# A change to a kernel

A Trainium2 kernel in raw Bass. Each change is traced through the code before it is run; then its result is given, and at the end why.

## The inputs

From the reference program:

~~~python
D_MODEL = 1024
BATCH = 1
SEQ = 256
DEPTH = 1
MEM_LEN = 256
DIFF_HEADS = 4
DIFF_HEAD_DIM = 64
DIFF_WIDTH = DIFF_HEADS * 2 * DIFF_HEAD_DIM
MOBA_HEADS = 8
MOBA_HEAD_DIM = 64
MOBA_WIDTH = MOBA_HEADS * MOBA_HEAD_DIM
MIX_WIDTH = DIFF_WIDTH + MOBA_WIDTH
MOBA_BLOCK = 256
MOBA_TOPK = 3
Q_BLOCK = 128
ROPE_THETA = 500000.0
ROT_DIM = 64 // 4
MEM_HEADS = 4
MEM_HEAD_DIM = D_MODEL // MEM_HEADS
N_EXPERTS = 32
TOP_K = 4
D_FF = D_MODEL
SWIGLU_ALPHA = 1.702
SWIGLU_LIMIT = 7.0
LN_EPS = 1e-5
RMS_EPS = 1e-5
DEEPNORM_ALPHA = (2.0 * DEPTH) ** 0.25
DEEPNORM_BETA = (8.0 * DEPTH) ** -0.25
kernel_name = "hybrid_diffattn_moba_memxattn_moe_deepnorm"
~~~

The reference program's inputs, by name, type and shape:

~~~text
x: float32 [1, 256, 1024]
mem: float32 [1, 256, 1024]
w_in: float32 [1, 1024, 3072]
diff_lambda_q1: float32 [1, 64]
diff_lambda_k1: float32 [1, 64]
diff_lambda_q2: float32 [1, 64]
diff_lambda_k2: float32 [1, 64]
diff_subln_g: float32 [1, 128]
w_mix_out: float32 [1, 1024, 1024]
ln1_g: float32 [1, 1024]
ln1_b: float32 [1, 1024]
mem_ln_g: float32 [1024]
mem_ln_b: float32 [1024]
w_mem_q: float32 [1, 1024, 1024]
w_mem_kv: float32 [1, 1024, 2048]
w_mem_o: float32 [1, 1024, 1024]
ln2_g: float32 [1, 1024]
ln2_b: float32 [1, 1024]
w_router: float32 [1, 1024, 32]
b_router: float32 [1, 32]
w_mlp1: float32 [1, 32, 1024, 2048]
b_mlp1: float32 [1, 32, 2048]
w_mlp2: float32 [1, 32, 1024, 1024]
b_mlp2: float32 [1, 32, 1024]
ln3_g: float32 [1, 1024]
ln3_b: float32 [1, 1024]
~~~

## The kernel

This version passes the check below. Parts that the changes do not touch are left out, as marked.

~~~python
from contextlib import ExitStack
import math
import numpy as np
import concourse.bass as bass
from concourse import mybir
F32 = mybir.dt.float32
F32R = mybir.dt.float32r
BF16 = mybir.dt.bfloat16
I32 = mybir.dt.int32
ALU = mybir.AluOpType
ACT = mybir.ActivationFunctionType
AX = mybir.AxisListType
ds = bass.ds
P = 128
D = 1024
S = 256
NT = S // P
KC = D // P
# ... lines 19 to 26 left out
E = 32
# ... lines 28 to 32 left out
EPS = 1e-5
ALPHA = 2.0 ** 0.25
LAMBDA_INIT = 0.2
BIG = 1e30
PIECES = 6
UP_PIECES = 4
NSLOT = 2 * PIECES
PLACE = [0, 2, 4, 6, 8, 12, 10, 14, 18, 16, 20, 22]
EARLY = {12: [0], 33: [1], 38: [2], 42: [3], 57: [4]}
UNITS = 4
RAW = 8
SPLIT = 6
BY_TILE = [(t, q) for t in range(NT) for q in range(2)]
# ... lines 46 to 52 stand in the diff
    row, col = np.arange(P)[:, None], np.arange(P)[None, :]
    c[:, C_ID:C_ID + P] = row == col
    causal = np.where(col <= row, 0.0, -BIG)
    c[:, C_MASK:C_MASK + P] = causal
    c[:, C_MASK + 2 * P:C_MASK + 3 * P] = causal
    c[:, C_TRI:C_TRI + P] = row < col
    c[:, C_IOTA:C_IOTA + SLOTS] = np.arange(SLOTS) + 1
    c[:, C_HOT:C_HOT + E + 1] = (row % E) == (np.arange(E + 1) % E)
    inv = (np.float32(500000.0) ** (-np.arange(0, 2 * ROT, 2, dtype=np.float32) / np.float32(2 * ROT))).astype(np.float32)
    ang = np.arange(S, dtype=np.float32)[:, None] * inv[None, :]
    for t in range(NT):
        c[:, C_COS + ROT * t:C_COS + ROT * (t + 1)] = np.cos(ang[P * t:P * (t + 1)])
# ... lines 65 to 105 stand in the diff
def decoder_layer(nc, a):
    plan, bank_jobs = plan_banks()
    w_dram = {"in": a["w_in"][0], "kv": a["w_mem_kv"][0], "out": a["w_mix_out"][0],
              "q": a["w_mem_q"][0], "o": a["w_mem_o"][0]}
    with ExitStack() as ctx:
        def sb(name, shape, dt=F32):
            return ctx.enter_context(nc.sbuf_tensor(name, shape, dt))
        def sem(name):
            return ctx.enter_context(nc.semaphore(name))
        banks = [ctx.enter_context(nc.psum_tensor(f"bank{i}", [P, 512], F32)) for i in range(8)]
        live = sb("live", [P, 6144])
        live_at = nc.sbuf_base - 4 * 6144
        scores = live[:, 0:2 * GROUP * SEG].rearrange("p (a b c) -> p a b c", a=2, b=GROUP)
        kmT = live[:, 0:KC * S].rearrange("p (c n) -> p c n", c=KC)
        qmT = live[:, KC * S:2 * KC * S].rearrange("p (c n) -> p c n", c=KC)
        pm = live[:, 4096:6144].rearrange("p (h t n) -> p h t n", h=MEM_HEADS, t=NT)
        left_o = nc.alloc_sbuf_tensor_at("left_o", [P, 2, KC, S], F32R, offset=live_at)
        rT = live[:, 4096:6144].rearrange("p (c n) -> p c n", c=KC)
        rest = live[:, 4096:6144].rearrange("p (t n) -> p t n", t=NT)
        h_parts = live[:, 0:3072].bitcast(BF16).rearrange("p (t j n) -> p t j n", t=NT, j=3)
        x_e = live[:, 3072:3584].rearrange("p (c n) -> p c n", c=KC)
# ... lines 127 to 156 left out
        qT = at_place("qT", [P, 4, S], F32, 4)
        kT = at_place("kT", [P, 4, S], F32, 4, 4096)
        v = at_place("v", [P, NT, D], F32, 6)
        aT = at_place("aT", [P, GROUP, SEG], F32, 7)
        left_m = at_place("left_m", [P, 2, KC, S], F32R, 8)
        mem_o = at_place("mem_o", [P, NT, D], F32, 10)
        bias_f = at_place("bias_f", [96, 2 * FF], F32, 10)
        vm = at_place("vm", [P, NT, D], F32, 11)
        left = at_place("left", [P, 2, KC, S], F32R, 12)
# ... lines 166 to 173 left out
        def in_place(name, shape, dt, place):
# ... lines 175 to 177 left out
            assert at + size <= 8192
# ... lines 179 to 184 left out
        router_in_rows = in_place("router_in_rows", [P, KC, E], F32, 5)
        router_b = in_place("router_b", [P, KC, E], F32, 5)
        cols2 = in_place("cols2", [P, 2, KC], F32, 5)
# ... lines 188 to 192 left out
        router_g = in_place("router_g", [P, KC, E], F32, 23)
        folded = in_place("folded", [P, 2, E], F32, 23)
        b_router = in_place("b_router", [P, E], F32, 23)
        lg = in_place("lg", [P, NT, E], F32, 23)
# ... lines 197 to 219 left out
        var_ready, rstd_ready, ln_ready = sem("var_ready"), sem("rstd_ready"), sem("ln_ready")
# ... lines 221 to 241 left out
        def bank_for(pe, *name):
            b, n = plan[name]
            if n:
                pe.wait_ge(drained[b], n)
            return banks[b]
        def filled_by(*name):
            return filled[plan[name][0]]
        def drained_by(*name):
            return drained[plan[name][0]]
        def wait_filled(eng, *name):
            b, n = plan[name]
            eng.wait_ge(filled[b], n + 1)
            return banks[b]
        def wait_drained(eng, *name):
# ... lines 256 to 262 stand in the diff
            if q < UNITS - 1:
                eng.wait_ge(unit_used, (UNITS - 1) * blk + q + 1)
            else:
                wait_filled(eng, *last_job[blk])
        def expert_src(e, k):
            if k < UP_PIECES:
                r = 2 * P * k
                return a["w_mlp1"][0, ds(e, 1), r:r + 2 * P, :].rearrange("a (p c) n -> p (a c n)", c=2)
            r = 4 * P * (k - UP_PIECES)
            return a["w_mlp2"][0, ds(e, 1), r:r + 4 * P, :].rearrange("a (p c) n -> p (a c n)", c=4)
        def slot(k):
            return ring[:, PLACE[k]:PLACE[k] + 2, :].rearrange("p a n -> p (a n)")
# ... lines 275 to 279 left out
        def _(sp):
            def load_unit(u):
                tensor, cb = BLOCKS[u // UNITS]
                q = u % UNITS
                src = w_dram[tensor][256 * q:256 * (q + 1), 512 * cb:512 * (cb + 1)]
# ... lines 285 to 298 left out
            for t in range(NT):
                sp.dma_start(mem_o[:, t, :], a["mem"][0, P * t:P * (t + 1), :]).then_inc(mem_in[t], 16)
# ... lines 301 to 303 left out
            for i, name in enumerate(("diff_lambda_q1", "diff_lambda_q2", "diff_lambda_k1", "diff_lambda_k2")):
# ... lines 305 to 311 left out
            for i, name in enumerate(("ln2_g", "ln2_b")):
# ... lines 313 to 315 left out
            def free_slot(at):
                if at == 1:
                    wait_filled(sp, "Tmk", 1)
                elif at == 2:
                    wait_filled(sp, "S", 15)
                    wait_drained(sp, "S", 15)
# ... lines 322 to 325 left out
                elif at == 3:
                    wait_filled(sp, "PV", 11)
                elif at == 4:
                    wait_filled(sp, "kmT", 1, 3)
                elif at == 5:
                    wait_filled(sp, "qmT", 1, 3)
                elif at == 6:
                    wait_filled(sp, "PM", 3)
# ... lines 334 to 340 left out
                elif at == 10:
                    wait_unit_used(sp, 63)
                    sp.wait_ge(ln_ready, 12)
# ... lines 344 to 352 left out
            def wait_piece_used(before, k):
                if k == UP_PIECES - 1:
                    sp.wait_ge(up_done, before + 1)
                elif k == PIECES - 1:
                    sp.wait_ge(down_done, before + 1)
                else:
                    sp.wait_ge(pieces_used, before * (PIECES - 2) + (k + 1 if k < UP_PIECES else k))
# ... lines 360 to 363 left out
            for u in range(RAW, UNITS * len(BLOCKS)):
                wait_unit_used(sp, u - RAW)
                load_unit(u)
                if u == 33:
                    sp.wait_ge(ln_ready, 4)
                    load_gains(a["ln1_g"], a["ln1_b"])
                if u == 42:
                    wait_filled(sp, "oT", 1, 1)
                    for i in range(3):
                        sp.dma_start(bias_f[E * i:E * (i + 1), :], a["b_mlp1"][0]).then_inc(bias_in, 16)
                if u == 56:
                    sp.wait_ge(ln_ready, 8)
# ... lines 376 to 378 left out
            def load_expert(e, before, parity, pieces=range(PIECES)):
                for k in pieces:
                    wait_piece_used(before, k)
# ... lines 382 to 390 left out
            sweeps = sp.value_load(sweeps_i[0:1, 0:1], min_val=1, max_val=S // SLOTS)
# ... lines 392 to 397 left out
            for i, name in enumerate(("ln3_g", "ln3_b")):
                sp.dma_start(last_gb[:, i, :], row(a[name])).then_inc(last_gb_in, 16)
            for t in range(NT):
                for q in range(2):
                    sp.wait_ge(ln_ready, 12 + 2 * t + q + 1)
# ... lines 403 to 423 left out
        def _(pe):
            def turn_rows(name, src, t, q):
                b = bank_for(pe, name, t, q)
                for j in range(4):
                    c = 4 * q + j
                    last = pe.transpose(b[:, P * j:P * (j + 1)], src[:, t, P * c:P * (c + 1)], ident)
                last.then_inc(filled_by(name, t, q), 1)
            def turned_rows(name):
                def before(c):
                    if c % 4 == 0:
                        for t in range(NT):
                            wait_drained(pe, name, t, c // 4)
                return before
# ... lines 437 to 442 left out
            def project_rows(blk, act_, names, before=None, by_tile=False, between=None):
                b = [bank_for(pe, *names[t]) for t in range(NT)]
                for tiles in ([[0], [1]] if by_tile else [[0, 1]]):
                    for c in range(KC):
                        u = UNITS * blk + c // 2
                        if tiles[0] == 0:
                            if c % 2 == 0:
                                pe.wait_ge(low_ready, u + 1)
                            if before:
                                before(c)
                        if tiles[0] and between:
                            between(c)
                        for t in tiles:
                            mm = three_passes(b[t][:, :], [act_[:, part, c, P * t:P * (t + 1)] for part in range(2)],
                                              weights(u, c, slice(0, 512)), c == 0, c == KC - 1)
                            if c == KC - 1:
# ... lines 459 to 467 stand in the diff
                    if before:
                        before(c)
                    for j in range(4):
                        mm = three_passes(b[j][:, 0:S], weights(u, c, slice(P * j, P * (j + 1))),
                                          [act_[:, part, c, :] for part in range(2)], c == 0, c == KC - 1)
                        if c == KC - 1:
                            mm.then_inc(filled_by(name, cb, j), 1)
                    if c % 2 and c < KC - 1:
                        mm.then_inc(unit_used, 1)
            def turn_heads(kind, index):
                pe.wait_ge(roped, index + 1)
                for t in range(NT):
                    b = bank_for(pe, "T" + kind, t)
                    for j in range(4):
                        last = pe.transpose(b[:, P * j:P * (j + 1)], qk_raw[:, t, index % 2, P * j:P * (j + 1)], ident)
                    last.then_inc(filled_by("T" + kind, t), 1)
            def score_pair(m):
                b = [bank_for(pe, "S", m + i) for i in range(2)]
                rows = [slice(HD * i, HD * (i + 1)) for i in range(2)]
                j = m % 8 // 2
                for i in range(2):
                    pe.matmul(b[i][:, P:SEG], qT[rows[i], j, P:S], kT[rows[i], j, :], start=True, stop=True)
                for i in range(2):
                    pe.matmul(b[i][:, 0:P], qT[rows[i], j, 0:P], kT[rows[i], j, 0:P], start=True, stop=True)\
                        .then_inc(filled_by("S", m + i), 1)
            def probs_at(j):
                return (j // 2, 2 * (j % 2)) if j < 4 else (2 + (j - 4) // 4, (j - 4) % 4)
            def turn_probs(j):
# ... lines 496 to 500 left out
                b = bank_for(pe, "TA", j)
                for n in range(3):
                    last = pe.transpose(b[:, P * n:P * (n + 1)], scores[:, g % 2, i, P * n:P * (n + 1)], ident)
                last.then_inc(filled_by("TA", j), 1)
            def weigh(j):
                wait_drained(pe, "TA", j)
                b = bank_for(pe, "PV", j)
                w = P if j < 4 else HD
                col = P * j if j < 4 else 512 + HD * (j - 4)
                at = aT[:, j % GROUP, :]
                pe.matmul(b[:, 0:w], at[:, 0:P], v[:, 0, col:col + w], start=True, stop=True)
                pe.matmul(b[:, P:P + w], at[:, P:2 * P], v[:, 0, col:col + w], start=True, stop=False)
                pe.matmul(b[:, P:P + w], at[:, 2 * P:3 * P], v[:, 1, col:col + w], start=False, stop=True)\
                    .then_inc(filled_by("PV", j), 1)
            def turn_x(q):
                for t in range(NT):
                    pe.wait_ge(x_in[2 * q + t], 16)
                    turn_rows("xT", h, t, q)
            def other_half_of_x(c):
                if c == 2:
                    turn_x(1)
                turned_rows("xT")(c)
# ... lines 523 to 544 stand in the diff
            for t in range(NT):
                wait_drained(pe, "dv", t)
            turn_probs(0)
            for j in range(4):
                if j < 3:
                    turn_probs(j + 1)
                weigh(j)
            turn_heads("mq", 2)
            turn_heads("mk", 3)
            project_rows(6, left_m, (("vm", 0, 0), ("vm", 0, 1)), turned_rows("memT"))
            for k in ("Tmq", "Tmk"):
                for t in range(NT):
                    wait_drained(pe, k, t)
            for m in range(8, 16, 2):
                score_pair(m)
            project_rows(7, left_m, (("vm", 1, 0), ("vm", 1, 1)))
            for t in range(NT):
                wait_drained(pe, "mv", t)
            turn_probs(4)
            pe.wait_ge(o_ready, 1)
            for t in range(NT):
                turn_rows("oT", mem_o, t, 0)
            for j in range(4, 12):
# ... lines 568 to 584 stand in the diff
                for mt in range(2):
                    for t in range(NT):
                        n = 2 * mt + t
                        last = pe.transpose(b[:, P * n:P * (n + 1)], pm[:, hd, t, P * mt:P * (mt + 1)], ident)
                last.then_inc(filled_by("TP", hd), 1)
            def weigh_mem(hd):
                wait_drained(pe, "TP", hd)
                b = bank_for(pe, "PM", hd)
                for i in range(2):
                    c = 2 * hd + i
                    for mt in range(2):
                        mm = pe.matmul(b[:, S * i:S * (i + 1)], vm[:, mt, P * c:P * (c + 1)], pm[:, hd, mt, :],
                                       start=(mt == 0), stop=(mt == 1))
                mm.then_inc(filled_by("PM", hd), 1)
            for cb in range(2):
                project_cols(12 + cb, left, "qmT", cb, turned_rows("h1T") if cb == 0 else None)
                if cb == 1:
                    turn_mem_probs(0)
                    turn_mem_probs(1)
                for j in range(4):
                    wait_drained(pe, "kmT", cb, j)
                    wait_drained(pe, "qmT", cb, j)
                for hd in (2 * cb, 2 * cb + 1):
                    b = bank_for(pe, "MS", hd)
                    for t in range(NT):
                        for i in range(2):
                            mm = pe.matmul(b[:, S * t:S * (t + 1)], qmT[:, 2 * hd + i, P * t:P * (t + 1)],
                                           kmT[:, 2 * hd + i, :], start=(i == 0), stop=(i == 1))
                    mm.then_inc(filled_by("MS", hd), 1)
            for cb in range(2):
                for t in range(NT):
                    wait_drained(pe, "vm", cb, t)
# ... lines 617 to 622 left out
            def mem_outputs(c):
                if c % 2 == 0:
                    wait_drained(pe, "PM", c // 2)
            project_rows(14, left_o, (("mo", 0, 0), ("mo", 0, 1)), mem_outputs)
            def turn_sums(t, q):
                wait_drained(pe, "mo", q, t)
                turn_rows("rT", h, t, q)
# ... lines 630 to 635 left out
            def logits(t, chunks):
                b = bank_for(pe, "lg", t)
                for c in chunks:
                    if c % 4 == 0:
                        wait_drained(pe, "rT", t, c // 4)
                    mm = pe.matmul(b[:, 0:E], rT[:, c, P * t:P * (t + 1)], router_g[:, c, :],
                                   start=(c == 0), stop=(c == KC - 1))
                if chunks[-1] == KC - 1:
                    mm.then_inc(filled_by("lg", t), 1)
# ... lines 645 to 655 left out
            project_rows(15, left_o, (("mo", 1, 0), ("mo", 1, 1)), by_tile=True, between=between)
            logits(0, range(0, 2))
            turn_sums(1, 1)
            logits(0, range(2, KC))
            logits(1, range(KC))
            b = bank_for(pe, "rank", 0)
            pe.wait_ge(mask_ready, 1)
            pe.matmul(b[:, 0:E], tri_b[:, :], mask_b[:, 0, :], start=True, stop=True).then_inc(filled_by("rank", 0), 1)
            pe.wait_ge(drained[3], bank_jobs[3])
            pe.wait_ge(first_ready, 1)
            pe.wait_ge(ln_ready, 10)
            gather_first(0, 0)
            b = bank_for(pe, "rank", 1)
# ... lines 669 to 672 left out
            pe.matmul(b[:, E:2 * E], ones_b[:, :], mask_b[:, 1, :], start=False, stop=True)\
                .then_inc(filled_by("rank", 1), 1)
# ... lines 675 to 677 left out
            pe.wait_ge(ln_ready, 11)
            gather_first(1, 0).then_inc(first_half, 1)
            pe.wait_ge(ln_ready, 12)
# ... lines 681 to 685 left out
            def gather():
                for c in range(KC):
# ... lines 688 to 714 left out
            def exchange(now, before):
                pe.wait_ge(pick_w_ready, now)
                if before is not None:
                    pe.wait_ge(y_ready, before)
# ... lines 719 to 721 left out
                if before is not None:
                    pe.wait_ge(back_ready, before)
# ... lines 724 to 727 left out
            def serve(now, before, piece, first=False, gather_early=False):
# ... lines 729 to 737 left out
                for k in range(KC):
# ... lines 739 to 742 left out
                    for n in range(2):
                        for g in range(2):
                            col = 2048 * (k % 2) + 1024 * g + 512 * n
                            mm = pe.matmul(up[n][64 * g:64 * g + SLOTS, :], x_e[:, k, :],
                                           slot(at)[:, col:col + 512], start=False, stop=(k == KC - 1))
                    if k % 2:
                        mm.then_inc(pieces_used if k < KC - 1 else up_done, 1)
# ... lines 750 to 756 left out
                exchange(now, before)
# ... lines 758 to 784 left out
            with pe.Fori(1, E // 2 - 1) as i:
                for parity in range(2):
                    before = pe.snap(2 * i + parity)
                    serve(pe.snap(before + 1), before, piece_of(parity, pe.snap(16 * i + 16)))
# ... lines 789 to 791 left out
            sweeps = pe.value_load(sweeps_i[0:1, 0:1], min_val=1, max_val=S // SLOTS)
            with pe.If(sweeps > 1):
                with pe.Fori(1, sweeps) as s:
                    with pe.Fori(0, E // 2) as i:
                        for parity in range(2):
                            before = pe.snap(s * E + 2 * i + parity)
                            serve(pe.snap(before + 1), before,
# ... lines 799 to 804 left out
        def _(act):
# ... lines 806 to 813 left out
            def copy_rows(name, dst, tiles):
                for t, q in tiles:
# ... lines 816 to 819 left out
            def split(count):
                for _ in range(count):
                    u = units[0]
                    units[0] += 1
                    act.wait_ge(unit_in[u % RAW], 16 * (u // RAW + 1))
                    if u >= SPLIT:
                        wait_unit_used(act, u - SPLIT)
                    act.activation(w_high[:, (u + 2) % SPLIT], w_raw[:, u % RAW], ACT.Copy).then_inc(high_ready, 1)
            def split_rows(name, dst, tiles):
                for t, q in tiles:
                    b = wait_filled(act, name, t, q)
                    act.activation(dst[:, 0, 4 * q:4 * q + 4, P * t:P * (t + 1)],
                                   b[:, :].rearrange("p (c n) -> p c n", c=4), ACT.Copy).then_inc(left_high, 1)
# ... lines 833 to 849 left out
            def copy_probs(j):
                b = wait_filled(act, "TA", j)
                if j >= GROUP:
                    wait_filled(act, "PV", j - GROUP)
                act.activation(aT[:, j % GROUP, :], b[:, 0:SEG], ACT.Copy).then_inc(drained_by("TA", j), 1)
# ... lines 855 to 857 left out
            def copy_cols(name, cb, dst):
                for j in range(4):
                    b = wait_filled(act, name, cb, j)
                    act.activation(dst[:, 4 * cb + j, :], b[:, 0:S], ACT.Copy).then_inc(drained_by(name, cb, j), 1)
            def split_pair(hd):
                b = wait_filled(act, "PM", hd)
                act.activation(left_o[:, 0, 2 * hd:2 * hd + 2, :], b[:, :].rearrange("p (c n) -> p c n", c=2), ACT.Copy)\
                    .then_inc(left_high, 1)
            split_rows("xT", left, BY_HALF[0:NT])
            split(2)
            split_rows("xT", left, BY_HALF[NT:])
            split(6)
            copy_raw(0, "dq")
            split(4)
            copy_raw(1, "dk")
            act.wait_ge(lam_sums, 1)
            act.activation(lam[:, 2:4], lam[:, 0:2], ACT.Exp).then_inc(lam_exp, 1)
            split(4)
            for t in range(NT):
                copy_to(v[:, t, 0:512], "dv", t)
            copy_heads("dq")
            copy_heads("dk")
            split_rows("memT", left_m, BY_TILE)
            exps(0)
            split(4)
            exps(1)
            copy_raw(0, "mq")
            split(4)
            copy_raw(1, "mk")
            split(4)
            for t in range(NT):
                copy_to(v[:, t, 512:1024], "mv", t)
            for j in range(4):
                copy_probs(j)
            copy_heads("mq")
            copy_heads("mk")
            for j in range(4):
                wait_drained(act, "PV", j)
                for t in range(NT):
                    if j or t:
                        act.wait_ge(squared, 2 * j + t)
                    act.activation(square[:, :], mem_o[:, t, P * j:P * (j + 1)], ACT.Square,
                                   accum_out=rms[:, 0, 4 * t + j:4 * t + j + 1]).then_inc(squared, 1)
            split(4)
            def copy_vm(cb):
                for t in range(NT):
                    copy_to(vm[:, t, 512 * cb:512 * (cb + 1)], "vm", cb, t)
            def mem_exps(hd):
                b = wait_filled(act, "MS", hd)
                act.wait_ge(mem_max, hd + 1)
                for t in range(NT):
                    last = act.activation(pm[:, hd, t, :], b[:, S * t:S * (t + 1)], ACT.Exp,
                                          bias=mem_s[:, 1, hd, t:t + 1], scale=MEM_SCALE,
                                          accum_out=mem_s[:, 2, hd, t:t + 1])
                last.then_inc(drained_by("MS", hd), 1)
            copy_vm(0)
            exps(2)
# ... lines 915 to 931 stand in the diff
            bias_part(1)
            split(4)
            copy_cols("qmT", 0, qmT)
            bias_part(2)
            mem_exps(0)
            mem_exps(1)
            split(4)
            copy_cols("qmT", 1, qmT)
            def copy_mem_probs(hd):
                copy_to(pm[:, hd, :, :].rearrange("p t n -> p (t n)"), "TP", hd)
            copy_mem_probs(0)
            copy_mem_probs(1)
            mem_exps(2)
            mem_exps(3)
            split_pair(0)
# ... lines 947 to 951 left out
            split(4)
            assert units[0] == UNITS * len(BLOCKS)
            copy_rows("rT", rT, [(0, 0), (1, 0), (0, 1), (1, 1)])
            def h_part(part, t):
                if part:
                    act.wait_ge(rest_ready[t], part)
                else:
                    act.wait_ge(ln_ready, 8 + 2 * (t + 1))
                    wait_filled(act, "mo", 1, 1)
                act.activation(h_parts[:, t, part, :], rest[:, t, :] if part else h[:, t, :], ACT.Copy)\
                    .then_inc(part_ready[t], 1)
            def take_tokens(q=None):
                chunks = slice(0, KC) if q is None else slice(4 * q, 4 * q + 4)
                act.activation(x_e[:, chunks, :], banks[7 if q else 3][:, :].rearrange("p (c n) -> p c n", c=KC)[:, chunks, :], ACT.Copy)\
# ... lines 966 to 972 left out
            for t in range(NT):
                last = act.activation(route[:, 2, t, :], lg[:, t, :], ACT.Exp, bias=small[:, t:t + 1], scale=1.0)
# ... lines 975 to 978 left out
            act.activation(wtT, banks[2][0:E, 0:S], ACT.Copy).then_inc(wtT_ready, 1)
# ... lines 980 to 983 left out
            sweeps = act.value_load(sweeps_i[0:1, 0:1], min_val=1, max_val=S // SLOTS)
# ... lines 985 to 997 left out
        def _(dve):
# ... lines 999 to 1003 left out
            def copy_rows(name, dst, tiles):
                for t, q in tiles:
# ... lines 1006 to 1009 left out
            def split(count):
                for _ in range(count):
                    u = units[0]
                    units[0] += 1
                    dve.wait_ge(high_ready, u + 1)
                    dve.tensor_tensor(w_low[:, u % RAW], w_raw[:, u % RAW], w_high[:, (u + 2) % SPLIT].bitcast(F32),
                                      ALU.subtract).then_inc(low_ready, 1)
# ... lines 1017 to 1020 left out
            def split_rows(name, dst, tiles):
                for t, q in tiles:
                    b = wait_filled(dve, name, t, q)
                    at = (slice(4 * q, 4 * q + 4), slice(P * t, P * (t + 1)))
                    low_part(dst[:, 1, at[0], at[1]], b[:, :].rearrange("p (c n) -> p c n", c=4),
                             dst[:, 0, at[0], at[1]], name, t, q)
# ... lines 1027 to 1031 left out
            def apply_norm(n, x, src, gb=gb):
                halves = [slice(0, 512), slice(512, D)]
                for q in range(2):
# ... lines 1035 to 1038 left out
                    dve.scalar_tensor_tensor(out=x[:, halves[q]], in0=x[:, halves[q]], scalar=ln_s[:, n, 1:2],
                                             in1=gb[:, 1, halves[q]], op0=ALU.mult, op1=ALU.add).then_inc(ln_ready, 1)
            def centre(t, q):
                x = h[:, t, 512 * q:512 * (q + 1)]
                wait_filled(dve, "rT", t, q)
                step(dve.scalar_tensor_tensor(out=x, in0=x, scalar=mv_ln[:, 4 + t, 0:1], in1=gb[:, 0, 512 * q:512 * (q + 1)],
                                              op0=ALU.subtract, op1=ALU.mult))
            def stretch(t, q):
                x = h[:, t, 512 * q:512 * (q + 1)]
                dve.wait_ge(rstd_ready, 4 + t + 1)
                dve.scalar_tensor_tensor(out=x, in0=x, scalar=ln_s[:, 4 + t, 1:2], in1=gb[:, 1, 512 * q:512 * (q + 1)],
                                         op0=ALU.mult, op1=ALU.add).then_inc(ln_ready, 1)
            def token_logits(t):
                b = wait_filled(dve, "lg", t)
                dve.scalar_tensor_tensor(out=lg[:, t, :], in0=folded[:, 0, :], scalar=small[:, 6 + t:7 + t], in1=b[:, 0:E],
                                         op0=ALU.mult, op1=ALU.add).then_inc(drained_by("lg", t), 1)
                wait_drained(dve, "lg", t)
                dve.wait_ge(rstd_ready, 4 + t + 1)
                step(dve.scalar_tensor_tensor(out=lg[:, t, :], in0=lg[:, t, :], scalar=ln_s[:, 4 + t, 1:2],
                                              in1=folded[:, 1, :], op0=ALU.mult, op1=ALU.add))
                step(dve.max(best[:, t, :], lg[:, t, :]))
                dve.tensor_scalar(small[:, t:t + 1], best[:, t, 0:1], -1.0, None, ALU.mult).then_inc(best_ready, 1)
                step(dve.memset(best[:, t, TOPK:8], 3e38))
                step(dve.match_replace(route[:, 0, t, :], best[:, t, :], lg[:, t, :], -BIG))
                dve.tensor_tensor(mask_b[:, t, :], route[:, 0, t, :], lg[:, t, :], ALU.not_equal).then_inc(mask_ready, 1)
                dve.tensor_tensor(route[:, 1, t, :], route[:, 0, t, :], lg[:, t, :], ALU.not_equal).then_inc(mask_ready, 1)
            def place(t):
                b = wait_filled(dve, "rank", t)
# ... lines 1067 to 1069 left out
                if t == 0:
                    ins.then_inc(drained_by("rank", 0), 1)
                    wait_drained(dve, "rank", 0)
# ... lines 1073 to 1076 left out
            def residual(name, cb, t):
                b = wait_filled(dve, name, cb, t)
                x = h[:, t, 512 * cb:512 * (cb + 1)]
                dve.scalar_tensor_tensor(out=x, in0=x, scalar=ALPHA, in1=b[:, :], op0=ALU.mult, op1=ALU.add)\
                    .then_inc(drained_by(name, cb, t), 1)
# ... lines 1082 to 1108 left out
            def mask_group(g):
                if g >= 2:
                    wait_filled(dve, "TA", 2 * (g - 2) + 1)
                for i in range(GROUP):
                    m = GROUP * g + i
                    b = wait_filled(dve, "S", m)
                    dve.tensor_tensor(scores[:, g % 2, i, :], b[:, 0:SEG], mask, ALU.add).then_inc(drained_by("S", m), 1)
                wait_drained(dve, "S", GROUP * g + GROUP - 1)
                dve.tensor_reduce(top_max[:, g, 0, :], scores[:, g % 2, :, 0:P], AX.X, ALU.max)
                step(dve.tensor_reduce(top_max[:, g, 1, :], scores[:, g % 2, :, P:SEG], AX.X, ALU.max))
                dve.tensor_scalar(top_max[:, g], top_max[:, g], -SCALE, None, ALU.mult).then_inc(max_ready, 1)
# ... lines 1120 to 1136 left out
            split_rows("xT", left, BY_HALF[0:NT])
            split(2)
            split_rows("xT", left, BY_HALF[NT:])
            split(3)
            for t in range(NT):
                dve.wait_ge(mem_in[t], 16)
                for q in range(2):
                    last = half_stats(t, q, mem_o[:, t, 512 * q:512 * (q + 1)])
                step(last)
                variance(t)
            split(3)
# ... lines 1148 to 1156 left out
            gains = [cols2[:, i, :].rearrange("p (c a) -> p c a", a=1).broadcast_to([P, KC, E]) for i in range(2)]
            dve.tensor_tensor(router_g[:, :, :], router_in_rows[:, :, :], gains[0], ALU.mult)
            step(dve.tensor_tensor(router_b[:, :, :], router_in_rows[:, :, :], gains[1], ALU.mult))
            dve.tensor_reduce(router_sums[:, 0, :], router_g[:, :, :].rearrange("p c e -> p e c"), AX.X, ALU.add)
            step(dve.tensor_reduce(router_sums[:, 1, :], router_b[:, :, :].rearrange("p c e -> p e c"), AX.X, ALU.add))
            dve.memset(router_b[:, 0:P // E, :], 1.0).then_inc(sums_ready, 1)
            split(4)
            dve.wait_ge(const_in, 16)
            rope(0, "dq")
            dve.wait_ge(gb_in, 32)
            for t in range(NT):
                apply_norm(t, mem_o[:, t, :], [mem_o[:, t, 0:512], mem_o[:, t, 512:1024]])
            dve.wait_ge(lam_exp, 1)
# ... lines 1170 to 1184 stand in the diff
            mix_group(1)
            split(2)
            rope(2, "mq")
            rope(3, "mk")
            split(4)
            for j in range(4):
                b = wait_filled(dve, "PV", j)
                dve.tensor_copy(mem_o[:, :, P * j:P * (j + 1)], b[:, 0:2 * P].rearrange("p (t n) -> p t n", t=NT))\
                    .then_inc(drained_by("PV", j), 1)
            dve.wait_ge(squared, 8)
            dve.tensor_scalar(rms[:, 1, :], rms[:, 0, :], 1.0 / P, EPS, ALU.mult, ALU.add).then_inc(rms_var, 1)
            dve.wait_ge(rms_rstd, 1)
            for t in range(NT):
                for j in range(4):
                    o = mem_o[:, t, P * j:P * (j + 1)]
# ... lines 1200 to 1202 left out
            split(4)
            mask_group(2)
            mask_group(3)
            split(2)
            split_rows("oT", left, BY_HALF[0:NT])
            invert(2)
            invert(3)
            for j in range(8):
                b = wait_filled(dve, "PV", 4 + j)
                for t in range(NT):
                    last = dve.tensor_scalar(mem_o[:, t, 512 + HD * j:512 + HD * (j + 1)], b[:, P * t:P * t + HD],
                                             recips[:, 2 + j // 4, t, j % 4:j % 4 + 1], None, ALU.mult)
                last.then_inc(drained_by("PV", 4 + j), 1)
                if j in (1, 2):
                    split(1)
            wait_drained(dve, "PV", 11)
            dve.memset(small[:, 8:16], 0.0).then_inc(o_ready, 1)
# ... lines 1220 to 1230 stand in the diff
                rows = slice(0, 64 - E * i)
                dve.tensor_tensor(bias_f[rows, :], bias_f[rows, :], bias_parts[rows, :], ALU.subtract)\
                    .then_inc(bias_rest, 1)
            split(4)
            bias_left(0)
            split(4)
            bias_left(1)
            def mem_softmax(heads):
                for hd in heads:
                    b = wait_filled(dve, "MS", hd)
                    step(dve.tensor_reduce(mem_s[:, 0, hd, :], b[:, :].rearrange("p (t n) -> p t n", t=NT), AX.X, ALU.max))
                    dve.tensor_scalar(mem_s[:, 1, hd, :], mem_s[:, 0, hd, :], -MEM_SCALE, None, ALU.mult)\
                        .then_inc(mem_max, 1)
                for hd in heads:
                    wait_drained(dve, "MS", hd)
# ... lines 1246 to 1250 left out
            split(4)
            mem_softmax((2, 3))
            for hd in range(MEM_HEADS):
                b = wait_filled(dve, "PM", hd)
                low_part(left_o[:, 1, 2 * hd:2 * hd + 2, :], b[:, :].rearrange("p (c n) -> p c n", c=2),
                         left_o[:, 0, 2 * hd:2 * hd + 2, :], "PM", hd)
            split(4)
# ... lines 1258 to 1272 left out
            first_halves(4, "mo")
            dve.wait_ge(gb_in, 96)
            for t in range(NT):
                residual("mo", 1, t)
                wait_drained(dve, "mo", 1, t)
# ... lines 1278 to 1294 left out
            b = wait_filled(dve, "rank", 1)
            dve.tensor_reduce(small[:, 8:9], b[:, E:2 * E], AX.X, ALU.max).then_inc(drained_by("rank", 1), 1)
            wait_drained(dve, "rank", 1)
# ... lines 1298 to 1321 left out
            sweeps = dve.value_load(sweeps_i[0:1, 0:1], min_val=1, max_val=S // SLOTS)
            with dve.Fori(0, sweeps) as s:
                with dve.Fori(0, E) as e:
# ... lines 1325 to 1329 left out
                    for n in range(2):
                        hid = banks[n][:, :].rearrange("p (j c) -> p j c", c=2)
                        last = dve.tensor_scalar(glu[:, S * n:S * (n + 1)], hid[:, :, 0], LIMIT, None, ALU.min)
                    last.then_inc(glu_ready, 1)
                    for n in range(2):
                        hid = banks[n][:, :].rearrange("p (j c) -> p j c", c=2)
                        last = dve.tensor_scalar(lin[:, S * n:S * (n + 1)], hid[:, :, 1], LIMIT, -LIMIT, ALU.min, ALU.max)
# ... lines 1337 to 1345 left out
                    dve.tensor_copy(back[:, :, :], banks[2][:, 0:S].rearrange("p (t n) -> p t n", t=NT))\
# ... lines 1347 to 1364 left out
def kernel(**inputs):
# ... lines 1366 to 1369 left out
    for name in _INS:
        x = np.ascontiguousarray(inputs[name])
        if name == "w_router":
            x = np.ascontiguousarray(x[0].reshape(KC, P, E).transpose(1, 0, 2))
        arrays[f"in_{name}"] = x
        args[name] = nc.dram_tensor(f"in_{name}", x.shape, mybir.dt.from_np(x.dtype), kind="ExternalInput").ap()
    for name in ("ln2_g", "ln2_b"):
        cols = np.ascontiguousarray(np.asarray(inputs[name])[0].reshape(KC, P).T)
# ... lines 1378 to 1382 left out
    args["out"] = nc.dram_tensor("out", (1, S, D), F32, kind="ExternalOutput").ap()
    decoder_layer(nc, args)
    return _run(nc, [arrays], core_ids=[0]).results[0]["out"]
~~~

## The check

Each version is built for the chip and then run in the instruction-level simulator with its race detector on. The run must end, and the outputs must be finite and agree with the reference within bounds. A version can fail by a data race, a semaphore race, a deadlock, NaN or inf, wrong values, a read of memory that it has not written, or a refusal by the build. The simulator fills memory that was never written with NaN and refuses most reads of bytes that still belong to an earlier tile. The race detector takes semaphore waits and drains, with what follows from them, as order. Queue order serves between TensorE's matmuls and transposes, except in the row-tile case below; on another engine it does not order a compute instruction's write after an earlier compute instruction's read, whatever the distance. It also counts as data races, when nothing orders them, two engines on one PSUM bank and 32-partition quadrant, reads included; two matmuls from different row tiles of one tiling mode into one bank and quadrant; and two Pool instructions in which different Q7 cores both read or both write the same 16 partitions, the cores being counted from each operand's start partition. A wait on an engine's compute instruction covers its earlier compute instructions. Most reads of SBUF or PSUM bytes last written under another tensor's name are refused, padding included.

## Change 1, to the kernel above

~~~diff
--- before.py
+++ after.py
@@ -46,7 +46,7 @@
 BY_HALF = [(t, q) for q in range(2) for t in range(NT)]
 C_ID, C_IOTA, C_HOT, C_MASK, C_COS, C_SIN, C_TRI = 0, 128, 192, 225, 609, 625, 641
 C_KEPT, C_TRIG_END, C_END = 225, 641, 769
-BLOCKS = [("in", b) for b in range(6)] + [("kv", 2), ("kv", 3), ("out", 0), ("out", 1), ("kv", 0), ("kv", 1),
+BLOCKS = [("in", b) for b in range(6)] + [("kv", 2), ("kv", 3), ("kv", 0), ("out", 0), ("out", 1), ("kv", 1),
                                           ("q", 0), ("q", 1), ("o", 0), ("o", 1)]
 def shape_constants():
     c = np.zeros((P, C_END), np.float32)
@@ -65,41 +65,40 @@
         c[:, C_SIN + ROT * t:C_SIN + ROT * (t + 1)] = np.sin(ang[P * t:P * (t + 1)])
     return c
 def plan_banks():
-    jobs = [("xT", t, 0) for t in range(NT)] + [("dq", t) for t in range(NT)] + [("xT", t, 1) for t in range(NT)]
-    jobs += [(k, t) for k in ("dk", "dv") for t in range(NT)]
-    jobs += [("cs",)]
-    jobs += [(k, t) for k in ("Tdq", "Tdk") for t in range(NT)]
-    jobs += [("memT", t, q) for t in range(NT) for q in range(2)]
-    jobs += [("S", m) for m in range(8)]
-    jobs += [(k, t) for k in ("mq", "mk", "mv") for t in range(NT)]
-    jobs += [("TA", 0), ("TA", 1), ("PV", 0), ("TA", 2), ("PV", 1), ("TA", 3), ("PV", 2), ("PV", 3)]
-    jobs += [(k, t) for k in ("Tmq", "Tmk") for t in range(NT)]
-    jobs += [("vm", 0, t) for t in range(NT)]
-    jobs += [("S", m) for m in range(8, 16)]
-    jobs += [("vm", 1, t) for t in range(NT)]
-    jobs += [("TA", 4), ("oT", 0, 0), ("oT", 1, 0)]
+    plan, used, by_age = {}, [0] * 8, list(range(8))
+    def take(names, allowed=range(8)):
+        for name in names:
+            b = next(b for b in by_age if b in allowed)
+            by_age.remove(b)
+            by_age.append(b)
+            plan[name] = (b, used[b])
+            used[b] += 1
+    def tiles(*name):
+        return [name + (t,) for t in range(NT)]
+    take([("xT", t, 0) for t in range(NT)] + tiles("dq") + [("xT", t, 1) for t in range(NT)])
+    take(tiles("dk") + tiles("dv") + tiles("Tdq") + tiles("Tdk"))
+    take([("memT", t, q) for t in range(NT) for q in range(2)])
+    take([("S", m) for m in range(8)] + [("cs",)])
+    take(tiles("mq") + tiles("mk") + tiles("mv"))
+    take([("TA", 0), ("TA", 1), ("PV", 0), ("TA", 2), ("PV", 1), ("TA", 3), ("PV", 2), ("PV", 3)])
+    take(tiles("Tmq") + tiles("Tmk") + tiles("vm", 0) + [("S", m) for m in range(8, 16)] + tiles("vm", 1))
+    take([("kmT", 0, j) for j in range(4)])
+    free = [b for b in range(8) if b not in [plan["kmT", 0, j][0] for j in range(4)]]
+    take([("TA", 4), ("oT", 0, 0), ("oT", 1, 0)], free)
     for m in range(4, 12):
-        jobs += ([("TA", m + 1)] if m < 11 else []) + [("PV", m)]
-    jobs += [("oT", 0, 1), ("oT", 1, 1)]
-    jobs += [("mix", cb, t) for cb in range(2) for t in range(NT)]
-    jobs += [("kmT", 0, j) for j in range(4)]
-    jobs += [("h1T", t, q) for t in range(NT) for q in range(2)]
-    jobs += [("kmT", 1, j) for j in range(4)]
-    jobs += [("qmT", 0, j) for j in range(4)] + [("MS", 0), ("MS", 1)]
-    jobs += [("qmT", 1, j) for j in range(4)] + [("TP", 0), ("TP", 1), ("MS", 2), ("MS", 3)]
-    jobs += [("PM", 0), ("TP", 2), ("PM", 1), ("TP", 3), ("PM", 2), ("PM", 3)]
-    jobs += [("mo", cb, t) for cb in range(2) for t in range(NT)]
-    plan, used = {}, [0] * 8
-    for n, name in enumerate(jobs):
-        b = (n - len(jobs)) % 8
-        plan[name] = (b, used[b])
-        used[b] += 1
-    assert sorted(plan["mo", 1, t][0] for t in range(NT))[0] >= 4
-    late = [(("rT", 0, 0), 0), (("rT", 1, 0), 1), (("rT", 0, 1), 2), (("rT", 1, 1), 3), (("lg", 0), 0), (("lg", 1), 1),
-            (("rank", 0), 2), (("rank", 1), 2)]
-    for name, b in late:
-        plan[name] = (b, used[b])
-        used[b] += 1
+        take(([("TA", m + 1)] if m < 11 else []) + [("PV", m)], free)
+    take([("oT", 0, 1), ("oT", 1, 1)], free)
+    take(tiles("mix", 0) + tiles("mix", 1))
+    take([("h1T", t, q) for t in range(NT) for q in range(2)])
+    take([("kmT", 1, j) for j in range(4)])
+    take([("qmT", 0, j) for j in range(4)] + [("MS", 0), ("MS", 1)])
+    take([("qmT", 1, j) for j in range(4)] + [("TP", 0), ("TP", 1), ("MS", 2), ("MS", 3)])
+    take([("PM", 0), ("TP", 2), ("PM", 1), ("TP", 3), ("PM", 2), ("PM", 3)])
+    take(tiles("mo", 0))
+    take(tiles("mo", 1), range(4, 8))
+    for name, b in ((("rT", 0, 0), 0), (("rT", 1, 0), 1), (("rT", 0, 1), 2), (("rT", 1, 1), 3), (("lg", 0), 0), (("lg", 1), 1),
+                    (("rank", 0), 2), (("rank", 1), 2)):
+        take([name], [b])
     for b, (t, g) in enumerate((t, g) for t in range(NT) for g in range(2)):
         plan[("Y", t, g)] = (4 + b, used[4 + b])
     return plan, used
@@ -256,7 +255,7 @@
             b, n = plan[name]
             eng.wait_ge(drained[b], n + 1)
         last_job = [("dq", 1), ("dk", 1), ("dv", 1), ("mq", 1), ("mk", 1), ("mv", 1), ("vm", 0, 1), ("vm", 1, 1),
-                    ("mix", 0, 1), ("mix", 1, 1), ("kmT", 0, 3), ("kmT", 1, 3), ("qmT", 0, 3), ("qmT", 1, 3),
+                    ("kmT", 0, 3), ("mix", 0, 1), ("mix", 1, 1), ("kmT", 1, 3), ("qmT", 0, 3), ("qmT", 1, 3),
                     ("mo", 0, 1), ("mo", 1, 1)]
         def wait_unit_used(eng, u):
             blk, q = u // UNITS, u % UNITS
@@ -459,9 +458,9 @@
                                 mm.then_inc(filled_by(*names[t]), 1)
                         if c % 2 and c < KC - 1 and tiles[-1] == NT - 1:
                             mm.then_inc(unit_used, 1)
-            def project_cols(blk, act_, name, cb, before=None):
+            def project_cols(blk, act_, name, cb, before=None, chunks=range(KC)):
                 b = [bank_for(pe, name, cb, j) for j in range(4)]
-                for c in range(KC):
+                for c in chunks:
                     u = UNITS * blk + c // 2
                     if c % 2 == 0:
                         pe.wait_ge(low_ready, u + 1)
@@ -523,22 +522,22 @@
             turn_x(0)
             for i, kind in enumerate(("dq", "dk", "dv")):
                 project_rows(i, left, ((kind, 0), (kind, 1)), other_half_of_x if i == 0 else None)
+            turn_heads("dq", 0)
+            turn_heads("dk", 1)
+            pe.wait_ge(ln_ready, 4)
+            for t in range(NT):
+                for q in range(2):
+                    turn_rows("memT", mem_o, t, q)
+            for k in ("Tdq", "Tdk"):
+                for t in range(NT):
+                    wait_drained(pe, k, t)
+            for m in range(0, 8, 2):
+                score_pair(m)
             b = bank_for(pe, "cs")
             pe.wait_ge(sums_ready, 1)
             pe.matmul(b[:, 0:2 * E], router_b[:, 0:P // E, :].rearrange("p c n -> p (c n)"),
                       router_sums[:, :, :].rearrange("p a n -> p (a n)"), start=True, stop=True)\
                 .then_inc(filled_by("cs"), 1)
-            turn_heads("dq", 0)
-            turn_heads("dk", 1)
-            pe.wait_ge(ln_ready, 4)
-            for t in range(NT):
-                for q in range(2):
-                    turn_rows("memT", mem_o, t, q)
-            for k in ("Tdq", "Tdk"):
-                for t in range(NT):
-                    wait_drained(pe, k, t)
-            for m in range(0, 8, 2):
-                score_pair(m)
             project_rows(3, left, (("mq", 0), ("mq", 1)))
             project_rows(4, left, (("mk", 0), ("mk", 1)))
             project_rows(5, left, (("mv", 0), ("mv", 1)))
@@ -568,17 +567,20 @@
                 if j < 11:
                     turn_probs(j + 1)
                 weigh(j)
+                if j < 10:
+                    project_cols(8, left_m, "kmT", 0, chunks=[j - 4])
+            project_cols(8, left_m, "kmT", 0, chunks=[6, 7])
             pe.wait_ge(o_ready, 2)
             for t in range(NT):
                 turn_rows("oT", mem_o, t, 1)
-            project_rows(8, left, (("mix", 0, 0), ("mix", 0, 1)), turned_rows("oT"))
-            project_rows(9, left, (("mix", 1, 0), ("mix", 1, 1)), by_tile=True)
-            project_cols(10, left_m, "kmT", 0)
-            for t in range(NT):
+            project_rows(9, left, (("mix", 0, 0), ("mix", 0, 1)), turned_rows("oT"))
+            project_rows(10, left, (("mix", 1, 0), ("mix", 1, 1)), by_tile=True)
+            for t in range(NT):
+                project_cols(11, left_m, "kmT", 1, chunks=[range(0, 4), range(4, 7)][t])
                 for q in range(2):
                     pe.wait_ge(ln_ready, 4 + 2 * t + q + 1)
                     turn_rows("h1T", h, t, q)
-            project_cols(11, left_m, "kmT", 1)
+            project_cols(11, left_m, "kmT", 1, chunks=[7])
             def turn_mem_probs(hd):
                 pe.wait_ge(pm_ready, hd + 1)
                 b = bank_for(pe, "TP", hd)
@@ -915,17 +917,19 @@
             exps(3)
             split(2)
             copy_probs(4)
+            copy_vm(1)
             split_rows("oT", left, BY_HALF[0:NT])
-            copy_vm(1)
             for j in range(5, 12):
                 copy_probs(j)
                 if j < 7:
                     split(1)
+            split(1)
             split_rows("oT", left, BY_HALF[NT:])
-            split(6)
+            split(1)
+            copy_cols("kmT", 0, kmT)
+            split(4)
             bias_part(0)
             split(6)
-            copy_cols("kmT", 0, kmT)
             split_rows("h1T", left, BY_TILE)
             split(4)
             copy_cols("kmT", 1, kmT)
@@ -1170,15 +1174,15 @@
             step(dve.tensor_scalar(lam[:, 4:5], lam[:, 3:4], lam[:, 2:3], LAMBDA_INIT, ALU.subtract, ALU.subtract))
             rope(1, "dk")
             split(4)
+            split_rows("memT", left_m, BY_TILE)
+            mask_group(0)
+            split(2)
+            mask_group(1)
             b = wait_filled(dve, "cs")
             dve.tensor_copy(folded[:, 0, :], b[:, 0:E])
             dve.tensor_tensor(folded[:, 1, :], b[:, E:2 * E], b_router[:, :], ALU.add).then_inc(drained_by("cs"), 1)
             wait_drained(dve, "cs")
             dve.memset(small[:, 12:13], 0.0).then_inc(folded_ready, 1)
-            split_rows("memT", left_m, BY_TILE)
-            mask_group(0)
-            split(2)
-            mask_group(1)
             split(2)
             mix_group(0)
             split(2)
@@ -1220,11 +1224,10 @@
             split_rows("oT", left, BY_HALF[NT:])
             split(4)
             first_halves(2, "mix")
-            split(1)
+            split(5)
             finish(2, "mix", 0, 64)
             split(3)
             finish(2, "mix", 1, 64)
-            split(4)
             split_rows("h1T", left, BY_TILE)
             def bias_left(i):
                 dve.wait_ge(bias_cast, i + 1)
~~~

### Trace

1. The hunks, in diff order.
 - `BLOCKS`: ("kv", 0) moves to block 8 (units 32..35), out 0 and out 1 become blocks 9 and 10, kv 1 stays 11.
 - `plan_banks`: the round-robin plan becomes least-recently-used. `kmT 0` is placed before TA 4, and TA/oT/PV 4..11 are limited to the four other banks. `cs` goes after S 7, h1T before kmT 1, and mo 1 into banks 4..7.
 - `last_job`: entries 8..10 permuted.
 - `project_cols`: takes `chunks`.
 - PE: the `cs` matmul moves after the score pairs 0..7. kmT 0 is interleaved with the TA/PV loop and kmT 1 with the h1T turns.
 - ACT: `copy_vm(1)` moves before the oT split. The `split` counts are redistributed, and `copy_cols("kmT", 0)` comes before bias_part(0).
 - DVE: the `cs` fold moves after mask_group(1); split(1)..split(4) becomes split(5).

2. The bank plan by hand. Until kmT 0 every take is unrestricted, so the bank is the index mod 8. xT/dq/xT take 0..5, dk and dv 6,7,0,1, Tdq/Tdk 2..5, memT 6,7,0,1, S0..S7 2..7,0,1, and cs 2. mq..mv take 3..7,0; TA0..PV3 (indices 33..40) take 1..7,0; Tmq/Tmk 1..4; vm 0 5,6; S8..S15 7,0..6; vm 1 7,0. kmT 0 takes 1,2,3,4, so `free` = [0,5,6,7].
 Then TA4 5, oT(0,0) 6, oT(1,0) 7, TA5 0, PV4 5, TA6 6, PV5 7, TA7 0, PV6 5, and so on to TA11 0, PV10 5, PV11 6, oT(0,1) 7, oT(1,1) 0. mix takes 1..4, h1T 5,6,7,0, kmT 1 1..4, qmT 0 5,6,7,0, MS0/1 1,2, qmT 1 3..6, TP0/1 7,0, MS2/3 1,2. PM0 takes 3, TP2 4, PM1 5, TP3 6, PM2 7, PM3 0, mo 0 1,2, mo 1 4,5.

3. Does PE fill each bank in plan order? kmT 1 now starts before h1T on PE, though it is planned after. The banks are 1..4 against 5,6,7,0, so no bank sees the swap. kmT 0 is filled after the TA/PV jobs planned later, again on disjoint banks. The order within each bank holds.

4. Can an interleaved transpose spoil the open kmT 0 accumulation? The Trainium skill's PSUM page says that clearing `has_written` covers one bank and the written quadrants. kmT 0 holds banks 1..4 alone until `stop` at c = 7, and every interleaved job lies in 0,5,6,7. Repeated calls pass `c == 0` and `c == KC - 1` from the true c, so there is one start and one stop. The chunks are j-4 = 0..5, then [6,7]; for kmT 1 they are 0..3, 4..6, [7]. Each c occurs once.

5. Does the repeated `bank_for` block? It waits for drained >= n, an earlier job's count. For kmT 0 those are S10..S13, drained in mask_group(2) and mask_group(3), which DVE reaches without kmT. For kmT 1 they are the four mix jobs, the last of them drained in `finish(2, "mix", 1, 64)`.

6. Could PE and DVE close a cycle there? DVE splits total 36 at PV6, 40 after `split_rows("oT", left, BY_HALF[NT:])`, 45 after split(5), 48 after split(3). Block 9 needs low_ready up to 40 and block 10 up to 44, both before `finish`. split(3) makes units 45..47, and ACT waits used(39), used(40), used(41). These are mix(0,1) filled and unit_used counts 31 and 32, raised in block 10's second tile pass, which needs nothing from `finish`. The bodies of `finish` and `first_halves` are left out; the printed arguments fit residual draining both halves.

7. ACT split counts: 32 before copy_vm(0), 34 before copy_probs(4), 35 and 36 at j = 5, 6, 37 after the loop, 38 after the second oT split, 42 after kmT 0, 48 before h1T, 52 next. The total is unchanged.
 The waits: unit 34 needs used(28), unit 35 used(29), unit 36 used(30), unit 37 used(31) = vm(1,1), all block 7. Units 38..41 need used(32..35), block 8, with `last_job[8]` = kmT(0,3), already awaited by copy_cols. Units 42..44 need used(36..38), block 9.
 PE c = 0 and c = 2 need low_ready 33 and 34, made before DVE's oT split. c = 4 (j = 8) needs 35, made after PV5; c = 6 needs 36, made after PV6. All are earlier on PE.

8. Is the ACT order around oT sound? oT(1,0) goes to bank 7 after vm(1,0), and TA5 to bank 0 after vm(1,1). ACT's oT split waits for oT(1,0), which waits for that drain. `copy_vm(1)` now stands before the split, so the cycle does not form. TA6 (bank 6) and PV5 (bank 7) wait for oT(0,0) and oT(1,0), drained by DVE after split(2), units 32 and 33, which ACT made before copy_probs(4). It runs.

9. mix 0 needs banks 1,2 drained of kmT 0. ACT does this after the second oT split and unit 37; that split needs oT(1,1), which PE issues before block 9. `mix` therefore starts after a finite chain.

10. Does kmT overwrite scores? `kmT` is live[0:2048] and scores are live[0:3072]. `copy_cols("kmT", 0, kmT)` writes live[0:1024], the bytes of group 2. It waits for kmT(0,j), whose c = 7 follows TA 11 on PE, so the transposes are past. ACT's exps and DVE's mask writes are ordered through PE's chain, whose readiness wait for the probabilities is in left-out lines of `turn_probs`. The old copy stood behind the same TA jobs.

11. The `cs` move. Bank 2 follows S0, drained by mask_group(0); DVE reaches the fold after mask_group(1), and neither needs cs. TA1 then waits for cs drained, and the fold precedes mix_group. DVE's split(2) of units 16, 17 needs ACT after exps(0), served by max_ready 1. router_b in place 5 is still read before S8, and slot 2 waits for S 15.
 The removed `wait_drained(dve, "cs")` ahead of memT: did it cover rope's accesses? PE waits `roped, index + 1` = 2 before memT, and DVE waits for memT filled, so rope is covered. The waiter on folded_ready is left out.

12. SP: u == 42 waits oT(1,1) before writing bias_f over mem_o. Unit 42 now belongs to out 1, needed only after oT. Piece 3 waits PV 11. Piece 4 overwrites left_m after kmT(1,3), the last left_m reader. `ring` reuse stays guarded.

13. Later banks. rT goes to 0..3 after PM3, mo(0,0), mo(0,1), PM0; turn_sums already waits for mo 0 drained. Bank 3 is waited for by `bank_jobs[3]`. Banks 4..7 end in mo 1 (4,5), TP3 and PM2, all drained before ln_ready 12. The gather's own waits on bank 7 are partly left out, but PM2 is drained earlier than the old mo job was.

14. h1T: ACT and DVE overwrite `left` after h1T filled, which follows block 10 on PE. The `left_high` order of xT, memT, oT, h1T is the same on both engines.

15. Weighing: no printed line leaves a cycle, an unordered bank access or a bad count. The riskiest new access is kmT 0's early copy over scores, closed by `b = wait_filled(act, name, cb, j)` behind c = 7. The next risk is PE waiting for mix drains inside block 11, closed by split(5) and split(3). The forecast is that it passes, with residual risk in left-out lines.

Verdict before the run: it passes the check (chance of passing: 86 in 100).

### Result

The version passed the check. It also gave the right result on a Trainium2 chip.

## Why change 1 passed

A near version deadlocked:

~~~text
DeadlockException: Deadlock detected!
simulate(): machine quiescent with 22 timeline(s) still parked — deadlock:
  core 0 I-1218: parked on SemWait { wait: SyncWait { sync_type: semaphore, id: 115, ant_name: Some("bank_drained7"), wait_mode: sem_ge_imm, wait_value: Some(7), wait_reg: None }, receive_overhead_ns: 29 }
  core 0 I-197: parked on SemWait { wait: SyncWait { sync_type: semaphore, id: 141, ant_name: Some("unit_used"), wait_mode: sem_ge_imm, wait_value: Some(25), wait_reg: None }, receive_overhead_ns: 0 }
[cut]
~~~

From that version to this one:

~~~diff
--- before.py
+++ after.py
@@ -576,9 +576,10 @@
             project_rows(9, left, (("mix", 0, 0), ("mix", 0, 1)), turned_rows("oT"))
             project_rows(10, left, (("mix", 1, 0), ("mix", 1, 1)), by_tile=True)
-            project_cols(11, left_m, "kmT", 1)
-            for t in range(NT):
+            for t in range(NT):
+                project_cols(11, left_m, "kmT", 1, chunks=[range(0, 4), range(4, 7)][t])
                 for q in range(2):
                     pe.wait_ge(ln_ready, 4 + 2 * t + q + 1)
                     turn_rows("h1T", h, t, q)
+            project_cols(11, left_m, "kmT", 1, chunks=[7])
             def turn_mem_probs(hd):
                 pe.wait_ge(pm_ready, hd + 1)
@@ -917,6 +918,6 @@
             split(2)
             copy_probs(4)
+            copy_vm(1)
             split_rows("oT", left, BY_HALF[0:NT])
-            copy_vm(1)
             for j in range(5, 12):
                 copy_probs(j)
@@ -930,7 +931,7 @@
             bias_part(0)
             split(6)
+            split_rows("h1T", left, BY_TILE)
+            split(4)
             copy_cols("kmT", 1, kmT)
-            split_rows("h1T", left, BY_TILE)
-            split(4)
             bias_part(1)
             split(4)
@@ -1224,9 +1225,8 @@
             split(4)
             first_halves(2, "mix")
-            split(1)
+            split(5)
             finish(2, "mix", 0, 64)
             split(3)
             finish(2, "mix", 1, 64)
-            split(4)
             split_rows("h1T", left, BY_TILE)
             def bias_left(i):
~~~

The easiest place to break is ACT's order around `oT`. The new plan places the four `kmT 0` jobs between vm 1 and TA 4, so `("oT", 1, 0)` takes bank 7 directly after `("vm", 1, 0)`. Counting from 0, bank 7 holds dk 1, memT (0,1), S5, mv 0, PV2, S8, vm (1,0), then oT (1,0). PE's `bank_for` therefore waits for `bank_drained7` >= 7, exactly the parked value.

The drain of vm (1,0) comes from ACT's `copy_vm(1)`. In the near version that call stood after `split_rows("oT", left, BY_HALF[0:NT])`, which waits for oT (1,0) to be filled. ACT waits for PE and PE for ACT. I-1218 is likely that PE transpose. I-197 waits for `unit_used` >= 25, which is unit 32 in block 8; it is likely SP's load of unit 40, a consequence, since PE never reaches block 8.

Moving `copy_vm(1)` ahead of the split breaks the cycle. The deciding rule comes from the code: each engine meets its waits in program order. The part of the message shown gives PE's side of the cycle; ACT's side is read from the code. In the kernel before the change the old order was harmless: the round-robin plan put oT (1,0) eight jobs after S12, whose drain comes from DVE's `mask_group`. The other lines that differ from the near version were not run separately.

The trace in hindsight. The forecast was right. Step 8 decided it: it places oT (1,0) in bank 7 after vm (1,0) and finds the cycle broken by the moved `copy_vm(1)`; the near version's message shows PE's wait in that cycle. Step 15 ranks the early kmT copy and the mix drains as the leading risks, and does not name the copy_vm order that step 8 had closed. Steps 5, 6, 10, 11 and 13 rested partly on left-out lines: the bodies of `finish` and `first_halves`, the wait in `turn_probs`, the waiter on `folded_ready`, and the gather's waits. The pass settles these for this run.

To carry over. When a bank plan is changed so that a job follows a different predecessor in its bank, check that the engine draining that predecessor does so before it waits for the new job to be filled.
